# Rework of the output phase's RMS statistics: scaled squares, a ScalarE square root plus reciprocal for the last row blocks, a table warm-up, and a reordered tail

A Trainium2 kernel in Tile, reviewed for correctness before it was run.

## The reference

~~~python
import jax, jax.numpy as jnp
from jax import lax
import numpy as np
D_MODEL = 1024
BATCH = 1
SEQ = 1024
DEPTH = 1
N_META = 16
CHUNK = 128
META_PAD = CHUNK - N_META
RET_HEADS = 4
RET_DK = 128
RET_DV = 256
ATT_HEADS = 8
ATT_GROUPS = 2
ATT_HD = 128
WINDOW = 128
ROPE_THETA = 10000.0
EPS = 1e-6
NEG_INF = -1e30
RET_QK = RET_HEADS * RET_DK
RET_V = RET_HEADS * RET_DV
ATT_Q = ATT_HEADS * ATT_HD
ATT_KV = ATT_GROUPS * ATT_HD
IN_SPLIT = (RET_QK, RET_QK, RET_V, RET_V, ATT_Q, ATT_KV, ATT_KV, ATT_Q, D_MODEL, D_MODEL)
D_IN = 2 * RET_QK + 2 * RET_V + 2 * ATT_Q + 2 * ATT_KV + 2 * D_MODEL
kernel_name = "hybrid_retention_swa_encoder_block"
def _rms_norm(x, w):
    xf = x.astype(jnp.float32)
    y = xf * lax.rsqrt(jnp.mean(xf * xf, axis=-1, keepdims=True) + EPS)
    return (y * w.astype(jnp.float32)).astype(x.dtype)
def _split_in(z):
    parts = []
    start = 0
    for size in IN_SPLIT:
        parts.append(z[..., start:start + size])
        start += size
    return parts
def _rotary(t, pos):
    d = t.shape[-1]
    half = d // 2
    inv = ROPE_THETA ** (-jnp.arange(half, dtype=jnp.float32) * 2.0 / d)
    ang = pos[:, None] * inv[None, :]
    cos = jnp.cos(ang)[None, :, None, :]
    sin = jnp.sin(ang)[None, :, None, :]
    tf = t.astype(jnp.float32)
    t1, t2 = tf[..., :half], tf[..., half:]
    return jnp.concatenate([t1 * cos - t2 * sin, t2 * cos + t1 * sin], axis=-1)
def _pad_front(t):
    return jnp.pad(t, ((0, 0), (META_PAD, 0)) + ((0, 0),) * (t.ndim - 2))
def _retention_direction(q, k, v, log_gamma, strict):
    B, L, H, DK = q.shape
    DV = v.shape[-1]
    nc = L // CHUNK
    q = q.reshape(B, nc, CHUNK, H, DK)
    k = k.reshape(B, nc, CHUNK, H, DK)
    v = v.reshape(B, nc, CHUNK, H, DV)
    idx = jnp.arange(CHUNK, dtype=jnp.float32)
    rel = idx[:, None] - idx[None, :]
    vis = (rel > 0) if strict else (rel >= 0)
    decay = jnp.where(vis[None], jnp.exp(jnp.where(vis, rel, 0.0)[None] * log_gamma[:, None, None]), 0.0)
    s = jnp.einsum("bnihd,bnjhd->bnhij", q, k) * decay[None, None]
    inner = jnp.einsum("bnhij,bnjhv->bnihv", s, v)
    k_decay = jnp.exp((CHUNK - 1 - idx)[:, None] * log_gamma[None, :])
    kv = jnp.einsum("bnjhd,bnjhv->bnhdv", k * k_decay[None, None, :, :, None], v)
    chunk_decay = jnp.exp(CHUNK * log_gamma)[None, :, None, None]
    def step(state, kv_c):
        return chunk_decay * state + kv_c, state
    _, s_prev = lax.scan(step, jnp.zeros((B, H, DK, DV), jnp.float32), jnp.moveaxis(kv, 1, 0))
    s_prev = jnp.moveaxis(s_prev, 0, 1)
    q_decay = jnp.exp((idx + 1.0)[:, None] * log_gamma[None, :])
    cross = jnp.einsum("bnihd,bnhdv->bnihv", q * q_decay[None, None, :, :, None], s_prev)
    return (inner + cross).reshape(B, L, H, DV)
def _bidirectional_retention(q, k, v, log_gamma_f, log_gamma_b):
    fwd = _retention_direction(q, k, v, log_gamma_f, False)
    flip = lambda t: jnp.flip(t, axis=1)
    bwd = flip(_retention_direction(flip(q), flip(k), flip(v), log_gamma_b, True))
    return fwd + bwd
def _windowed_sink_attention(q, k, v, sink):
    B, Lp, H, hd = q.shape
    G = k.shape[2]
    R = H // G
    nb = Lp // CHUNK
    qb = q.reshape(B, nb, CHUNK, G, R, hd)
    def band(t):
        tp = jnp.pad(t, ((0, 0), (CHUNK, CHUNK), (0, 0), (0, 0))).reshape(B, nb + 2, CHUNK, G, hd)
        return jnp.concatenate([tp[:, :-2], tp[:, 1:-1], tp[:, 2:]], axis=2)
    kb, vb = band(k), band(v)
    km, vm = k[:, META_PAD:CHUNK], v[:, META_PAD:CHUNK]
    qpos = jnp.arange(Lp).reshape(nb, CHUNK)
    kpos = (jnp.arange(nb)[:, None] - 1) * CHUNK + jnp.arange(3 * CHUNK)[None, :]
    kp = kpos[:, None, :]
    ok = (jnp.abs(qpos[:, :, None] - kp) <= WINDOW) & (kp >= CHUNK) & (kp < Lp)
    scale = ATT_HD ** -0.5
    s_band = jnp.einsum("bnqgrd,bnkgd->bngrqk", qb, kb) * scale
    s_band = jnp.where(ok[None, :, None, None], s_band, NEG_INF)
    s_meta = jnp.einsum("bnqgrd,bmgd->bngrqm", qb, km) * scale
    s = jnp.concatenate([s_band, s_meta], axis=-1)
    sink_l = sink.astype(jnp.float32).reshape(G, R)[None, None, :, :, None, None]
    m = jnp.maximum(jnp.max(s, axis=-1, keepdims=True), sink_l)
    p = jnp.exp(s - m)
    p = p / (jnp.sum(p, axis=-1, keepdims=True) + jnp.exp(sink_l - m))
    o = (jnp.einsum("bngrqk,bnkgd->bnqgrd", p[..., :3 * CHUNK], vb)
         + jnp.einsum("bngrqm,bmgd->bnqgrd", p[..., 3 * CHUNK:], vm))
    return o.reshape(B, Lp, H, hd)
def _hybrid_layer(h, pre_w, w_in, dec_f, dec_b, ret_nw, w_rb, sink, w_ab, w_o, post_w):
    B, T, _ = h.shape
    u = _rms_norm(h, pre_w)
    z = u @ w_in
    rq, rk, rv, rg, aq, ak, av, ag, gr, ga = _split_in(z)
    pos = jnp.arange(T, dtype=jnp.float32)
    rq = _pad_front(_rotary(rq.reshape(B, T, RET_HEADS, RET_DK), pos))
    rk = _pad_front(_rotary(rk.reshape(B, T, RET_HEADS, RET_DK), pos) * (RET_DK ** -0.5))
    rv = _pad_front(rv.reshape(B, T, RET_HEADS, RET_DV).astype(jnp.float32))
    lg_f = jax.nn.log_sigmoid(dec_f.astype(jnp.float32))
    lg_b = jax.nn.log_sigmoid(dec_b.astype(jnp.float32))
    o_r = _bidirectional_retention(rq, rk, rv, lg_f, lg_b)[:, META_PAD:]
    mu = jnp.mean(o_r, axis=-1, keepdims=True)
    var = jnp.mean(jnp.square(o_r - mu), axis=-1, keepdims=True)
    o_r = ((o_r - mu) * lax.rsqrt(var + EPS)).reshape(B, T, RET_V)
    o_r = o_r * ret_nw.astype(jnp.float32) * jax.nn.silu(rg.astype(jnp.float32))
    y_r = o_r.astype(h.dtype) @ w_rb
    aq = _pad_front(_rotary(aq.reshape(B, T, ATT_HEADS, ATT_HD), pos))
    ak = _pad_front(_rotary(ak.reshape(B, T, ATT_GROUPS, ATT_HD), pos))
    av = _pad_front(av.reshape(B, T, ATT_GROUPS, ATT_HD).astype(jnp.float32))
    o_a = _windowed_sink_attention(aq, ak, av, sink)[:, META_PAD:].reshape(B, T, ATT_Q)
    o_a = o_a * jax.nn.silu(ag.astype(jnp.float32))
    y_a = o_a.astype(h.dtype) @ w_ab
    mix = jax.nn.sigmoid(gr) * y_r + jax.nn.sigmoid(ga) * y_a
    out = mix @ w_o
    return h + _rms_norm(out, post_w)
def setup_inputs(seed: int = 0) -> dict:
    key = jax.random.key(seed)
    ks = jax.random.split(key, 12)
    f32 = jnp.float32
    nrm = jax.random.normal
    base_decay = jnp.log(2.0 ** (5.0 + jnp.arange(RET_HEADS, dtype=f32)) - 1.0)
    return {
        "x": nrm(ks[0], (BATCH, SEQ, D_MODEL), f32),
        "meta_tokens": nrm(ks[1], (N_META, D_MODEL), f32),
        "pre_norm_w": 1.0 + 0.02 * nrm(ks[2], (DEPTH, D_MODEL), f32),
        "w_in": nrm(ks[3], (DEPTH, D_MODEL, D_IN), f32) * D_MODEL ** -0.5,
        "ret_decay_fwd": base_decay[None] + 0.1 * nrm(ks[4], (DEPTH, RET_HEADS), f32),
        "ret_decay_bwd": base_decay[None] + 0.1 * nrm(ks[5], (DEPTH, RET_HEADS), f32),
        "ret_norm_w": 1.0 + 0.02 * nrm(ks[6], (DEPTH, RET_V), f32),
        "w_ret_branch": nrm(ks[7], (DEPTH, RET_V, D_MODEL), f32) * RET_V ** -0.5,
        "attn_sink": 0.5 * nrm(ks[8], (DEPTH, ATT_HEADS), f32),
        "w_attn_branch": nrm(ks[9], (DEPTH, ATT_Q, D_MODEL), f32) * ATT_Q ** -0.5,
        "w_out": nrm(ks[10], (DEPTH, D_MODEL, D_MODEL), f32) * D_MODEL ** -0.5,
        "post_norm_w": 1.0 + 0.02 * nrm(ks[11], (DEPTH, D_MODEL), f32),
    }
def reference(x, meta_tokens, pre_norm_w, w_in, ret_decay_fwd, ret_decay_bwd, ret_norm_w,
              w_ret_branch, attn_sink, w_attn_branch, w_out, post_norm_w):
    B = x.shape[0]
    meta = jnp.broadcast_to(meta_tokens.astype(x.dtype)[None], (B, N_META, x.shape[-1]))
    h = jnp.concatenate([meta, x], axis=1)
    for layer in range(DEPTH):
        h = _hybrid_layer(h, pre_norm_w[layer], w_in[layer], ret_decay_fwd[layer], ret_decay_bwd[layer],
                          ret_norm_w[layer], w_ret_branch[layer], attn_sink[layer], w_attn_branch[layer],
                          w_out[layer], post_norm_w[layer])
    return h[:, N_META:]
_drawn_inputs = setup_inputs
def setup_inputs(seed=0):
    import zlib
    import numpy as np
    out = dict(_drawn_inputs(seed))
    spreads = {}
    factors = {}
    for name, (base, spread) in spreads.items():
        noise = np.random.default_rng([zlib.crc32(name.encode()), seed]).standard_normal(out[name].shape)
        drawn = base * np.exp(spread * noise) if base else spread * noise
        out[name] = __import__('jax').numpy.asarray(drawn.astype(out[name].dtype))
    for name, factor in factors.items():
        out[name] = (out[name] * factor).astype(out[name].dtype)
    return out
~~~

## The kernel before

This version passed the check below.

Parts that the change does not touch are left out, as marked.

~~~python
from contextlib import ExitStack
import concourse.bass as bass
import concourse.tile as tile
from concourse import mybir
from concourse._compat import with_exitstack
F32 = mybir.dt.float32
R = mybir.dt.float32r
AF = mybir.ActivationFunctionType
ALU = mybir.AluOpType
D = 1024
SEQ = 1024
NM = 16
T = NM + SEQ
P = 128
KT = D // P
NB = SEQ // P
NH = 4
EPS = 1e-6
SCALE = 128 ** -0.5
PIECES = [(0, 272), (272, 528), (528, 784), (784, 1040)]
HALVES = [(16, 528), (528, 1040)]
MW = 416
LEFT = 48
FILL = (5, 4, 5, 9, 8, 4, 5, 4, 5, 4, 5, 4, 5, 4, 5, 4, 5, 8, 5, 5, 8, 4, 5, 4, 5, 4, 5, 4, 5, 4, 6)
AHEAD = 36
BETWEEN = 3, 4
PRE = {u: (2, 3) if u > 5 else (2,) for u in range(2, 14)}
U_QK, U_V, U_G = 0, 4, 8
U_AK, U_AV, U_AQ, U_AG = 12, 13, 14, 18
U_GR, U_GA = 22, 26
# ... lines 31 to 33 left out
def block_kernel(ctx: ExitStack, tc: tile.TileContext, x0, xT, x, meta, w_in, w_rb, w_ab, w_out, post_w,
                 rope, tab, out):
    nc = tc.nc
    PSUM = bass.MemoryType.PSUM
    keep = ctx.enter_context(tc.tile_pool(name="keep", bufs=1))
    edge = ctx.enter_context(tc.tile_pool(name="edge", bufs=1, side="right"))
    w_stack = ExitStack()
    wp = w_stack.enter_context(tc.tile_pool(name="wp", bufs=1, side="right"))
    ps = ctx.enter_context(tc.tile_pool(name="ps", bufs=1, reuse_waits="tile", space=PSUM))
    dram = ctx.enter_context(tc.tile_pool(name="dram", bufs=1, space=bass.MemoryType.DRAM))
    banks = {"pj": 3, "p1": 2, "p2": 2, "p3": 1}
    def bank(tag, name):
        return ps.tile([P, 512], F32, tag=tag, bufs=banks[tag], name=name)
    pj, p1, p2, p3 = ((lambda name, tag=tag: bank(tag, name)) for tag in banks)
    oTr_d = dram.tile([KT, P, SEQ], F32, tag="oTr", name="oTr_d")
    oTa_d = dram.tile([KT, P, SEQ], F32, tag="oTa", name="oTa_d")
    rows_d = dram.tile([T], F32, tag="rows", name="rows_d")
    mx_d = dram.tile([KT, P, SEQ], F32, tag="mx", name="mx_d")
    tg_d = dram.tile([2 * KT, P, SEQ], F32, tag="tg", name="tg_d")
    e_d = {(u, p): dram.tile([P, 512], F32, tag=f"e{u}{p}", name=f"e{u}_{p}") for u in PRE for p in PRE[u]}
    xs_d = [dram.tile([4, P, 2, 512], F32, tag=f"xs{i}", name=f"xs{i}") for i in range(2)]
    pre_d = {n: [dram.tile([P, 4, 512], F32, tag=f"pre{n}{s}", name=f"pre{n}{s}") for s in range(2)]
# ... lines 56 to 72 left out
    vec = keep.tile([P, 2 * KT], F32, name="vec")
    nsink = edge.tile([P, 24], F32, name="nsink")[:, 0:4]
    dtab = keep.tile([P, 28], F32, name="dtab")
    rcol = keep.tile([P, 9], F32, name="rcol")
    rbc = keep.tile([P, T], F32, name="rbc")
    rnw = keep.tile([P, KT], F32, name="rnw")
    mhalf = keep.tile([P, 40], F32, name="mhalf")
    nc.vector.memset(mhalf, -0.5)
    def fetch_w(src, u):
        raw = [keep.tile([P, 4, 256], F32, tag="wr", bufs=2, name=f"wr{u}_{s}") for s in range(2)]
# ... lines 83 to 86 left out
    def w_views(u, name, second=True):
        t = wp.tile([P, 2176], R, tag="wb" if second else "wa", bufs=2, name=name)
# ... lines 89 to 116 left out
    big = [keep.tile([P, KT, LEFT + T], R, name=f"big{s}") for s in range(2)]
# ... lines 118 to 127 left out
    xm = wp.tile([P, KT, 32 + NM], R, tag="xm", bufs=1, name="xm")
# ... lines 129 to 153 left out
    ra = ra_stack.enter_context(tc.tile_pool(name="ra", bufs=1, reuse_waits="tile"))
    ident = ra.tile([P, P], F32, name="ident")
    cr = ra.tile([P, T], F32, name="cr")
    sr = ra.tile([P, T], F32, name="sr")
    held = []
    BEHIND = ()
    def rope_late(t, a, b, o, nm):
        n = b - a
        m = ra.tile([P, 512], F32, tag="m", bufs=4, name=f"m_{nm}")
# ... lines 163 to 172 left out
    def rope_evac(t, a, b, o, nm):
        n = b - a
        m1, m2 = (ra.tile([P, 512], F32, tag="m", bufs=4, name=f"m{i}_{nm}") for i in (1, 2))
# ... lines 176 to 180 left out
    ra.tile([P, 48], F32, name="space_d")
    DT = ra.tile([P, NH, P], F32, tag="dt", bufs=1, name="DT")
    tabt = ra.tile([P, MW], F32, tag="tb", bufs=1, name="tabt")
    warm = ra.tile([P, 1], F32, name="warm")
    lg = ra.tile([P, 8], F32, name="lg")
    sumsq, ms, r2 = (ra.tile([P, 9], F32, name=n) for n in ("sumsq", "ms", "r2"))
    qd = ra.tile([P, 2 * NH, NB], F32, name="qd")
    kdr = ra.tile([P, 2 * NH, 9], F32, name="kdr")
    ra.tile([P, 8], F32, name="space_ra")
# ... lines 190 to 218 left out
    def decay_table(hs):
        for h in hs:
            t = ra.tile([P, 3 * P], F32, tag="rw", bufs=1, name=f"dd{h}")[:, 0:P]
# ... lines 222 to 225 left out
    def kp_tile(name, dt=F32):
        return ra.tile([P, 4 * 272 + NM], dt, tag="kp", bufs=2, name=name)
    def kr_tile(name):
        return kp_tile(name)[:, 0:4 * 272].rearrange("p (i e) -> p i e", i=4)
    def evac_qk0(*pieces):
# ... lines 231 to 233 left out
        for i in pieces:
# ... lines 235 to 237 left out
            else:
                o = ra.tile([P, 512], F32, tag="q", bufs=6, name=f"qr0_{i}")
# ... lines 240 to 242 left out
    with tc.tile_pool(name="setup", bufs=1, reuse_waits="tile") as st:
        neg, na, e, e2, s_, ss, acc = (st.tile([P, 8], F32, name=n) for n in (
            "neg", "na", "e", "e2", "s_", "ss", "acc"))
        ecst, ex = (st.tile([P, 32], F32, name=n)[:, 0:28] for n in ("ecst", "ex"))
        head = st.tile([P, 40 + T], F32, name="head")
        dect, idx = head[:, 16:24], head[:, 24:29]
        xr = [head[:, 40:]] + [st.tile([P, T], F32, tag="xr", bufs=KT - 1, name=f"xr{k}") for k in range(1, KT)]
        wt = [], []
        raws = []
        for i in range(2):
            raws.append(keep.tile([P, 4, 256], F32, tag="wr", bufs=2, name=f"wr0_{i}"))
# ... lines 254 to 327 left out
        for c in range(9):
            a, b = cols(c)
            t = st.tile([P, D if c < 6 else T], F32, tag="xn" if c < 6 else "xr", bufs=6 if c < 6 else KT - 1,
# ... lines 331 to 339 left out
        vmeta0 = ra.tile([P, 272], F32, tag="ak", bufs=2, name="vmeta0")[0:NM, 0:256]
        first = [projT(wv0, 0, "pv0_0", vmeta0), projT(wv0, 1, "pv0_1"), projT(wv0, 2, "pv0_2")]
    ra.tile([P, 16], F32, name="space_q")
# ... lines 343 to 356 left out
    def load_mask():
        mask.append(ra.tile([P, MW], F32, tag="tb", bufs=1, name="mask"))
# ... lines 359 to 377 left out
    va = va_stack.enter_context(tc.tile_pool(name="va", bufs=1, reuse_waits="tile"))
    vah = va.tile([P, NB, 256], R, name="vah")
    vm = va.tile([P, 256], R, name="vm")
    vmt = va.tile([NM, 256], F32, name="vmt")
# ... lines 382 to 385 left out
    rp = r_stack.enter_context(tc.tile_pool(name="rp", bufs=1, reuse_waits="tile"))
    rp.tile([P, 48], F32, name="space_v")
    def space(name, n):
        if name not in spaces:
            spaces.append(name)
            rp.tile([P, n], F32, name=name)
    spaces = []
    def gen_qk(h):
# ... lines 394 to 400 left out
        for i, (a, b) in enumerate(HALVES):
            t = yield from proj(w, 0, a, b, f"pq{h}_{i}")
            o = ra.tile([P, 512], F32, tag="q", bufs=6, name=f"qr{h}_{i}")
# ... lines 404 to 407 left out
    def retention(h, fill, begin=lambda: None):
# ... lines 409 to 413 left out
        vmeta = ra.tile([P, 272], F32, tag="ak", bufs=2, name=f"vmeta{h}")[0:NM, 0:256] if h else None
# ... lines 415 to 425 left out
        def stage1(c):
            n = NM if c == 0 else P
            pv = first.pop(0) if first else projT(wv, c, f"pv{h}_{c}", vmeta)
            if c:
                vh = rp.tile([P, 256], R, tag="vh", bufs=4, name=f"vh{h}_{c}")
                vl = rp.tile([P, 256], R, tag="vl", bufs=4, name=f"vl{h}_{c}")
# ... lines 432 to 444 left out
            for d in ("f", "b"):
# ... lines 446 to 457 left out
                a = rp.tile([P, P], R, tag="kh" + d, bufs=2, name=f"kh{d}{h}_{c}")
                b = rp.tile([P, P], R, tag="kl" + d, bufs=2, name=f"kl{d}{h}_{c}")
                nc.scalar.activation(a, tr[:, 0:P], AF.Copy, scale=sc)
                nc.vector.scalar_tensor_tensor(b, tr[:, 0:P], sc, a.bitcast(F32), op0=ALU.mult, op1=ALU.subtract)
                kd[d] = (a, b)
            s = None
            if c > 0:
                sd = rp.tile([P, P], F32, tag="sd", bufs=3, name=f"sd{h}_{c}")
                a = rp.tile([P, P], R, tag="sh", bufs=3, name=f"sh{h}_{c}")
                b = rp.tile([P, P], R, tag="sl", bufs=3, name=f"sl{h}_{c}")
# ... lines 468 to 472 left out
        def split_state(sr_, nm):
            space("space_S", 48)
            a = rp.tile([P, 256], R, tag="Sh", bufs=2, name=f"Sh{nm}")
            b = rp.tile([P, 256], R, tag="Sl", bufs=2, name=f"Sl{nm}")
# ... lines 477 to 479 left out
        def stage2(c):
            n, vh, vl, kd, s = st1.pop(c)
            if c > 0:
# ... lines 483 to 486 left out
                o = op[c - 1]
                nc.scalar.activation(o, pa[:, 0:256], AF.Copy, scale=rcol[:, c:c + 1])
                nc.vector.scalar_tensor_tensor(o, pa[:, 256:512], qdf(h, c), o, op0=ALU.mult, op1=ALU.add)
            if kd:
                pk = p2(f"pkv{h}_{c}")
            if "f" in kd:
# ... lines 493 to 496 left out
                new = rp.tile([P, 256], F32, tag="S", bufs=2, name=f"Sf{h}_{c}")
# ... lines 498 to 510 left out
        kvb = [None] + [rp.tile([P, 256], F32, tag="kvb", bufs=NB - 1, name=f"kvb{h}_{c}") for c in range(1, NB)]
        op = [rp.tile([P, 256], F32, tag="op", bufs=NB, name=f"op{h}_{c}") for c in range(NB)]
        for i in range(2):
            qh.append(rp.tile([P, 512], R, tag="qh", bufs=2, name=f"qh{h}_{i}"))
            ql.append(rp.tile([P, 512], R, tag="ql", bufs=2, name=f"ql{h}_{i}"))
            pool_hi(qh[i], q[i])
            dve_lo(ql[i], q[i], qh[i])
        for c in range(9):
# ... lines 519 to 527 left out
            if h == NH - 1 and c == 2:
                with tc.issue_after(state["vl"]):
                    pre_sums(6)
            if h == NH - 1 and c in (4, 6):
                fill(KT)
            if h == NH - 1 and 1 < c < 6:
                with tc.issue_after(state["vl"]):
                    turn_factors(*PIECES[c - 2])
            if h < NH - 1 and c == 4:
                with tc.issue_after(state["vl"]):
                    decay_table((h + 1,))
                if h == NH - 2:
# ... lines 540 to 544 left out
        def finish(c):
# ... lines 546 to 550 left out
            if c % 2 == 0:
                ost[0] = rp.tile([P, 2, 256], F32, tag="ost", bufs=2, name=f"ost{h}_{c}")
            w0 = P * ((c - 1) % 2)
            for e_ in range(2):
                nc.scalar.activation(ost[0][:, e_, w0:w0 + P], to[:, P * e_:P * e_ + P], AF.Copy,
                                     scale=rnw[:, 2 * h + e_:2 * h + e_ + 1])
            if c % 2 == 1:
                nc.sync.dma_start(
                    oTr_d[2 * h:2 * h + 2, :, P * (c - 1):P * (c + 1)].rearrange("e p t -> p e t"), ost[0])
        for c in range(NB, 0, -1):
            o = op[c - 1]
            if c > 1:
                nxt = kvb[c - 1]
                if c < NB:
                    nxt = rp.tile([P, 256], F32, tag="S", bufs=2, name=f"Sb{h}_{c}")
# ... lines 566 to 573 left out
            bs = rp.tile([P, 6], F32, tag="bs", bufs=2, name=f"bs{h}_{c}")
            mv = rp.tile([P, 2], F32, tag="mv", bufs=2, name=f"mv{h}_{c}")
            rs = rp.tile([P, 1], F32, tag="rs", bufs=2, name=f"rs{h}_{c}")
            nc.vector.bn_stats(bs, o)
            nc.vector.bn_aggr(mv, bs)
            near = nc.vector.tensor_scalar(rs, mv[:, 1:2], EPS, None, op0=ALU.add).ins
            nc.gpsimd.tensor_tensor(rs, rs, mhalf[:, 0:1], ALU.pow)
            state["n", c] = lambda o=o, mv=mv, rs=rs: nc.vector.tensor_scalar(o, o, mv[:, 0:1], rs, op0=ALU.subtract,
                                                                              op1=ALU.mult)
            if c < NB:
                with tc.issue_after(near):
                    state["n", c + 1]()
            if c < 8:
                with ExitStack() as behind:
                    for p in pins:
                        behind.enter_context(tc.issue_after(p))
                    fill(KT)
            if c == 1:
# ... lines 592 to 609 left out
    def split_q(hp, e_, i, js=(0, 1)):
        for j in js:
            at = hp // 2, 2 * i + j
            o = aq[hp][e_, i][:, 256 * j:256 * j + 256].rearrange("p (t q) -> p t q", q=32)
            if at not in aqs:
                aqs[at] = [aw.tile([P, 1024], R, tag=f"aq{t}", bufs=3, name=f"aq{t}{at[0]}_{at[1]}") for t in "hl"], set()
# ... lines 616 to 633 left out
    def gen_aq(hp, i, es=(0, 1)):
# ... lines 635 to 639 left out
        for e_ in es:
            t = yield from proj(wq[hp], P * e_, a, b, f"paq{hp}_{i}{e_}")
            o = ra.tile([P, 512], F32, tag="q", bufs=6, name=f"aq{hp}_{i}{e_}")
            rot = (rope_evac if (hp, i) == (1, 0) or (hp, e_) == (3, 1) else rope_late)(t, a, b, o, f"aq{hp}_{i}{e_}")
            aq[hp][e_, i] = o
            if (hp, i) == (1, 0):
# ... lines 646 to 650 left out
    def keys(g, i, apart=False):
# ... lines 652 to 658 left out
        if apart:
            lowers.append(lower)
        else:
            lower()
# ... lines 663 to 670 left out
    def gen_ak(g, pieces_=range(4)):
        if not wak:
            wak.append(load_w(w_in, U_AK))
        for i in pieces_:
            a, b = PIECES[i]
            t = yield from proj(wak[0], P * g, a, b, f"pak{g}_{i}")
            o = rotated_k[g, i] = ra.tile([P, 272], F32, tag="ak", bufs=2, name=f"akr{g}_{i}")
# ... lines 678 to 685 left out
    SUMS = ("T1", (0, 0), (0, 1), (0, 0)), ("T3", (0, 1), (1, 1), (0, 1)), ("T2", (1, 1), (1, 1), (0, 0)), (
        "T4", (1, 0), (1, 0), (1, 1))
    def sum_fetch(q):
        k, c = q // 2, slice(256 * (q % 2), 256 * (q % 2) + 256)
        for i in range(2):
            xsum[i] = t = ap.tile([P, 2, 256], F32, tag="xs", bufs=2, name=f"xs{i}{q}")
            nc.sync.dma_start(t, xT[4 * i + k, :, NM:T].rearrange("p (j t) -> p j t", j=2)[:, :, c])
    def sum_row(q, part):
        k, c = q // 2, slice(256 * (q % 2), 256 * (q % 2) + 256)
        if not part:
            for i, t in xsum.items():
                nc.scalar.activation(t, t, AF.Copy, scale=vec[:, 4 * i + k:4 * i + k + 1])
        x = {(i, j): t[:, j] for i, t in xsum.items() for j in range(2)}
        for _, o, a, b in SUMS[2 * part:2 * part + 2]:
# ... lines 700 to 709 left out
    def pre_split(k, i, behind):
        n, o, a, b = SUMS[i]
        x = w[k]
        with tc.issue_after(behind):
            nc.vector.tensor_tensor(x[o], x[a], x[b], ALU.subtract)
        h, l = (stage(f"w{n}{k}{e_}", s, R) for s, e_ in enumerate("hl"))
# ... lines 716 to 723 left out
    def pre_fetch(u, spare=False):
        n = P * len(PRE[u])
        if spare:
            t = wp.tile([P, 2176], R, tag="wa", bufs=2, name=f"we{u}").bitcast(F32)
            raw = [t[:, 1024 * j:1024 * j + 1024].rearrange("p (k e) -> p k e", k=4) for j in range(2)]
        else:
            raw = [keep.tile([P, 4, 256], F32, tag="wr", bufs=2, name=f"we{u}_{j}") for j in range(len(PRE[u]))]
# ... lines 731 to 744 left out
    def pre_parts(u):
# ... lines 746 to 748 left out
        dve_lo(l, t[:, :, 0:n], h)
        parts[u] = h, l
    def gen_pre(u):
        if u not in parts:
            if u not in fetched_w:
                pre_fetch(u)
                pre_sums(u)
            pre_parts(u)
        h, l = parts.pop(u)
        for p in PRE[u]:
            b = pj(f"pe{u}_{p}")
            m = slice(P * (p - 2), P * (p - 1))
            c = slice(NM + 512 * (p - 2), NM + 512 * (p - 1))
            for k in range(4):
                mm3(b, h[:, k, m], l[:, k, m], xh[4 + k][:, c], xl[4 + k][:, c], k == 0, k == 3, True)
                if k < 3:
                    yield
            o = ra.tile([P, 512], F32, tag="m", bufs=4, name=f"e{u}_{p}")
# ... lines 767 to 781 left out
    def all_pre():
        for u in PRE:
            yield from gen_pre(u)
    pre, fetched_w, parts = all_pre(), {}, {}
    softmax, last = [], {}
    def marks(*names):
        return [last[m] for m in names if m in last]
    with tc.issue_after(normed):
        evac_qk0(2)
        decay_table((0,))
        evac_qk0(3, 5)
    heads, drains = [], []
    def begin_head(h):
        works = ([gen_qk(h + 1), pieces(pre, (4, 4, 8)[h])] if h < 3 else
                 [gen_ak(0), pieces(pre, 8), last_keys(), gen_aq(0, 0)])
        fill, drain = filler(works)
        drains.append(drain)
        heads.append(retention(h, fill, (lambda: begin_head(h + 1)) if h < 3 else lambda: None))
        next(heads[h])
    with tc.issue_after(normed):
        nc.vector.tensor_tensor(qd, rcol[:, 1:9].unsqueeze(1).to_broadcast([P, 2 * NH, NB]),
                                dtab[:, 8:16].unsqueeze(2).to_broadcast([P, 2 * NH, NB]), ALU.mult)
    with tc.issue_after(rotated):
        begin_head(0)
        for h in range(NH):
            next(heads[h], None)
            drains[h]()
    val = [ra.tile([P, 512], R, tag="q", bufs=6, name=f"val{b}") for b in range(NB // 2)]
    def low_value(b):
        return val[b // 2][:, 256 * (b % 2):256 * (b % 2) + 256]
    def gen_av():
        w = load_w(w_in, U_AV)
        for c in range(9):
            mt = None if c else vmt
            t = projT(w, c, f"pav{c}", mt, {NB - 1: lambda: [last["to"]], NB: turn_last}.get(c))
            if c == 0:
                nc.scalar.activation(mt, mt, AF.Copy, scale=rcol[0:NM, 0:1])
                nc.vector.tensor_copy(vm[0:NM], mt)
                dve_lo(mt.bitcast(R), mt, vm[0:NM])
            else:
                if c == NB:
                    yield
                nc.scalar.activation(vah[:, c - 1], t[:, 0:256], AF.Copy, scale=rcol[:, c:c + 1])
                nc.vector.scalar_tensor_tensor(low_value(c - 1), t[:, 0:256], rcol[:, c:c + 1],
                                               vah[:, c - 1].bitcast(F32), op0=ALU.mult, op1=ALU.subtract)
# ... lines 827 to 841 left out
    r_stack.close()
    half = [slice(NM, NM + 512), slice(NM + 512, T)]
    B = {n: [big[s][:, 4 * i:4 * i + 4, LEFT + half[j].start:LEFT + half[j].stop] for s in range(2)]
         for n, i, j in (("B11", 0, 0), ("T1", 0, 1), ("B21", 1, 0), ("B22", 1, 1))}
    PROD = {1: ("A11", "B11"), 2: ("A12", "B21"), 3: ("S4", "B22"), 4: ("A22", "T4"), 5: ("S1", "T1"),
# ... lines 847 to 853 left out
    POST = {2: (0, 0), 7: (1, 1), 3: (0, 1), 4: (1, 0)}
    final = "o", 3, 4
    sub, mul, add = ALU.subtract, ALU.mult, ALU.add
    def stage(name, j=0, dt=F32):
        return (yp if j else lp).tile([P, 512], dt, tag=f"sg{int(j)}", bufs=8 if j else 7, name=name)
    def gtile(name):
        return gp.tile([P, 512], F32, tag="g", bufs=6, name=name)
# ... lines 861 to 864 left out
    class Phase:
# ... lines 866 to 876 left out
        def raw_tile(self, u, j):
            t = (lp if u % 2 else keep).tile([P, 4, 256], F32, tag="wr", bufs=2, name=f"wr{self.nm}{u}_{j}")
            self.raw[u, j] = t
            return t
        def split(self, u, p, src):
            h, l = (lp.tile([P, 4, P], R, tag=t, bufs=LEAD, name=f"{t}{self.nm}{u}_{p}") for t in ("lh", "ll"))
# ... lines 883 to 885 left out
        def prepare(self, u, p):
# ... lines 887 to 901 left out
            elif p == 7:
                t = lp.tile([P, 4, P], F32, tag="st", bufs=3, name=f"st{self.nm}{u}S3")
                g(t, self.block(u, "A11"), self.block(u, "A21"), sub)
                self.split(u, 7, t)
            elif p == 5:
                t = self.s[u] = lp.tile([P, 4, P], F32, tag="st", bufs=3, name=f"st{self.nm}{u}S")
                g(t, self.block(u, "A21"), self.block(u, "A22"), add)
                self.split(u, 5, t)
                g(t, t, self.block(u, "A11"), sub)
            elif p == 6:
                t = self.s[u]
                self.split(u, 6, t)
                if u in self.early or 3 in self.pre.get(u, ()):
                    del self.s[u]
                else:
                    g(t, self.block(u, "A12"), t, sub)
            elif u in self.early:
                t = lp.tile([P, 4, P], F32, tag="st", bufs=3, name=f"st{self.nm}{u}S4")
# ... lines 920 to 925 left out
        def product(self, u, p):
            if (self.nm, u, p) == final:
                return self.last_product(u, p)
            st = self.u.setdefault(u, {})
            at = {1: "X", 6: "X", 7: "W" if u in self.apart else "X", 5: "Y", 3: "V" if u in self.early or (self.nm, u) == final[:2] else "Y", 2: "Z",
                  4: "W" if u in self.apart else "X"}[p]
            new = at not in st
# ... lines 933 to 941 left out
        def last_product(self, u, p):
            h, l = self.ops.pop((u, p))
            o = self.u[u]["u3"]
            for a in (0, 256):
                t = bank(free.pop(0), f"b{self.nm}{u}_{p}_{a}")
                s = slice(a, a + 256)
                for k in range(4):
                    (bh, _), (bl, _) = (right(PROD[p][1], e_, k) for e_ in range(2))
                    if k == 3:
                        c = slice(a // 64, a // 64 + 4)
                        mm3(t[:, 0:256].rearrange("p (a c) -> p a c", a=4), h[:, k], l[:, k], bh[:, c], bl[:, c],
                            False, True)
# ... lines 954 to 958 left out
        def combine(self, u, p, st):
            def new(tag):
                return (lp if tag == "c1" else yp).tile([P, 512], F32, tag=tag, bufs=2, name=f"{tag}{self.nm}{u}")
# ... lines 962 to 967 left out
            def done(at):
                free.append(st[at][1])
            apart, early = u in self.apart, u in self.early
            if p == 1:
                copy("c1")
                e = self.e.pop((u, 2), None)
                if e is not None:
                    nc.vector.tensor_tensor(st["c1"], st["c1"], e, add)
                    self.post(u, 0, 0, st["c1"])
            elif p == 6 and (u, 3) in self.e:
                st["u2"] = new("u2")
                plus(st["u2"], self.e.pop((u, 3)), "X")
                self.post(u, 0, 1, plus(st["u2"], st["u2"], "Y"))
            elif p == 2:
                self.post(u, 0, 0, plus(st["c1"], st["c1"], "Z"))
                done("Z")
            elif p == 6:
                copy("u2")
                if (self.nm, u) == final[:2]:
# ... lines 987 to 990 left out
                if early:
                    plus(st["u2"], st["u2"], "V")
                    done("V")
                    self.post(u, 0, 1, plus(st["u2"], st["u2"], "Y"))
            elif p == 7 and not apart:
                copy("u3")
                if (self.nm, u) == final[:2]:
                    done("X")
            elif p == 3 and (self.nm, u) == final[:2]:
                self.post(u, 0, 1, plus(st["u2"], st["u2"], "V"))
                done("V")
            elif p == 3 and not early:
                self.post(u, 0, 1, plus(new("c5") if apart else st["u2"], st["u2"], "Y"))
                done("Y")
            elif p == 4 and apart:
                self.post(u, 1, 0, plus(st["u2"], st["u2"], "W"))
                done("W")
            elif p == 4:
                self.post(u, 1, 0, st["X"][0], new("c5"))
                done("X")
            if "u3" in st and "Y" in st and "c22" not in st:
                st["c22"] = plus(new("c5") if (self.nm, u) == final[:2] else st["u3"], st["u3"], "Y")
                self.post(u, 1, 1, st["c22"])
                if early or 3 in self.pre.get(u, ()) or (self.nm, u) == final[:2]:
                    done("Y")
    LEAD = 6
    ORDER = (1, 5, 6, 2, 7, 3, 4)
# ... lines 1018 to 1022 left out
    def get_pre(n):
        for s in range(2):
            m = B[n][s].shape[1]
            nc.sync.dma_start(B[n][s].bitcast(F32), pre_d[n][s][:, 0:m])
            if m < 4:
# ... lines 1028 to 1035 left out
    def refill(nm, src):
# ... lines 1037 to 1057 left out
        def step(at, n, f):
            for k, j in enumerate(n):
                at.setdefault(j, []).append(lambda k=k: f(k))
        def behind(f):
            def g(k):
                with tc.issue_after(ahead[0]):
                    f(k)
            return g
# ... lines 1066 to 1081 left out
        step(at, (-1, 0, 1, 3), minus((0, 1), (1, 0), (0, 1)))
        at[0].append(load(1, 0, (3,)))
        step(at, (0, 1, 2, 4), behind(split("T3", 0, 0)))
        step(at, (4, 5, 6, 7), behind(split("B22", 1, 1)))
        step(at, (7, 8, 9, 10), behind(split("T4", 0, 1)))
        return at
    def run(phases):
# ... lines 1089 to 1095 left out
        for u in (0, 1):
            hooks.setdefault(len(jobs) - len(ph_o.seq) - 11, []).insert(u, lambda u=u: ph_o.block(u, "A11"))
        for k, at in enumerate((16, 27, 46, 58)):
            hooks[at] = [lambda k=k: pre_load(k, act_src(w_out))]
# ... lines 1100 to 1126 left out
    def z_post(u, i, j, o, to=None):
        s = slice(512 * j, 512 * j + 512)
        to = o if to is None else to
        nc.vector.tensor_tensor(to, o, rbc[:, half[j]], mul)
        while late:
            late.pop()()
        if u >= 8:
            nc.scalar.activation(to, to, AF.Tanh, scale=0.5)
            nc.sync.dma_start(tg_d[2 * (u - 8) + i, :, s], to)
            return
# ... lines 1137 to 1140 left out
        def gated():
            nc.vector.tensor_tensor(to, to, v, mul)
            nc.sync.dma_start(d, to)
        late.append(gated)
    def kept(br, u, j):
        return br and j and u > 1
    def y_fetch(br):
        def fetch(u, i, j):
            s = slice(512 * j, 512 * j + 512)
            g = gtile(f"tg{br}_{u}{i}{j}")
            nc.sync.dma_start(g, tg_d[KT * br + 2 * u + i, :, s])
# ... lines 1152 to 1157 left out
    def y_post(br):
        def post(u, i, j, o, to=None):
            s = slice(512 * j, 512 * j + 512)
            to = o if to is None else to
            g, m = fetched.pop((br, u, i, j))
            nc.vector.scalar_tensor_tensor(to, g, 1.0, o, op0=ALU.add, op1=ALU.mult)
            d = mx_d[2 * u + i, :, s]
            if m is not None:
                for b in range(2):
                    if (b, 1) not in ph_o.raw:
                        ph_o.raw_tile(b, 1)
                    v = slice(256 * b, 256 * b + 256)
                    nc.vector.tensor_tensor(ph_o.raw[b, 1][:, 2 * (u - 2) + i, :], to[:, v], m[:, v], ALU.add)
            elif br:
                nc.gpsimd.dma_start(d, to, accum_op=ALU.add)
            else:
                nc.sync.dma_start(d, to)
        return post
    pw = rbc[:, 0:D]
    rows, xres = {}, {}
    def o_head():
        nc.sync.dma_start(pw, post_w.partition_broadcast(P))
        nc.vector.tensor_scalar(pw, pw, 0.5, None, op0=mul)
    def o_load(t, u, j):
        asked[:] = [nc.sync.dma_start(
            t, mx_d[4 * j:4 * j + 4, :, 256 * (u ^ 2):256 * (u ^ 2) + 256].rearrange("k p t -> p k t")).ins]
    def o_post(u, i, j, o, to=None):
        if not rows:
            o_head()
        r = 2 * (u ^ 2) + i
        s = slice(512 * j, 512 * j + 512)
        if r not in rows:
            rows[r] = (gp.tile([P, 3], F32, tag="ms2", bufs=4, name=f"ms2_{r}"), [], [])
            if u == 3:
                xres[i] = (lp if i else keep).tile([P, 4, 256], F32, tag="wr", bufs=2, name=f"xres{i}")
                xres[i] = xres[i].rearrange("p a b -> p (a b)")
                nc.sync.dma_start(xres[i], x[P * r:P * r + P])
        m2, parts, _ = rows[r]
        square(r, m2, j, o)
        to = o if to is None else to
        if u == 3:
            if not i:
                nc.vector.tensor_tensor(to, o, pw[:, s], mul)
            o = xres[i]
        parts.append((s, to, o))
        if len(parts) == 2:
            o_out(r)
    def square(r, m2, c, o):
        m1 = rows[r][2]
        jk = gtile(f"jk{r}_{c}")
        nc.scalar.activation(jk[:, 0:o.shape[1]], o, AF.Square, accum_out=m2[:, c:c + 1])
        if not m1:
            m1.append(gp.tile([P, 1], F32, tag="ms1", bufs=4, name=f"ms1_{r}"))
            nc.vector.tensor_scalar(m1[0], m2[:, c:c + 1], 0.25 / D, EPS, op0=ALU.mult, op1=ALU.add)
        else:
            nc.vector.scalar_tensor_tensor(m1[0], m2[:, c:c + 1], 0.25 / D, m1[0], op0=ALU.mult, op1=ALU.add)
    def o_out(r):
        m2, parts, (m1,) = rows[r]
        nc.gpsimd.tensor_tensor(m1, m1, mhalf[:, 0:1], ALU.pow)
        for s, to, o in parts:
            if r in (2, 3):
                nc.vector.scalar_tensor_tensor(to, to, m1, o[:, s], op0=ALU.mult, op1=ALU.add)
                nc.sync.dma_start(out[P * r:P * r + P, s], to)
                continue
            nc.vector.scalar_tensor_tensor(to, o, m1, pw[:, s], op0=ALU.mult, op1=ALU.mult)
            nc.gpsimd.dma_start(out[P * r:P * r + P, s], to, accum_op=ALU.add)
    def o_tail(o, a):
        m2, parts, _ = rows[3]
        s = slice(a, a + 256)
        square(3, m2, 2 * (a // 256), o[:, s])
        scaled = nc.vector.tensor_tensor(o[:, s], o[:, s], pw[:, s], mul).ins
        if a:
            with tc.issue_after(scaled):
                for c, t, _ in parts:
                    nc.vector.tensor_tensor(t, t, pw[:, c], mul)
            parts.append((slice(0, 512), o, xres[1]))
            o_out(3)
    seq = [(u, p) for p in (1, 7, 5, 6, 2, 3, 4) for u in (0, 1)]
    seq += [(2, 1), (2, 5), (3, 1), (2, 6), (3, 5), (2, 2), (2, 7), (3, 6), (2, 4), (2, 3), (3, 2), (3, 3), (3, 7),
            (3, 4)]
    ph_o = Phase("o", seq, o_load, o_post, apart=(0, 1))
    steps = run([(Phase("z", sequence(16, (1, 3, 2, 5, 6, 7, 4)), w_loader(w_in, gates), z_post, z_fetch,
                        early=(0, 1), pre=PRE),
                  act_src(oTr_d)),
                 (Phase("r", sequence(4), w_loader(w_rb), y_post(0), y_fetch(0)), act_src(oTa_d)),
                 (Phase("a", sequence(4), w_loader(w_ab), y_post(1), y_fetch(1)), act_src(w_out)),
                 (ph_o, None)])
    a_stack = ExitStack()
    aw = w_stack.enter_context(tc.tile_pool(name="aw", bufs=1, reuse_waits="tile", side="right"))
    ap = a_stack.enter_context(tc.tile_pool(name="ap", bufs=1, reuse_waits="tile"))
    ap.tile([P, 48], F32, name="space_p")
    raw = [wp.tile([P, 384], F32, tag="xm", bufs=1, name="raw0"), ra.tile([P, 3 * P], F32, tag="rw", bufs=1, name="raw1")]
    mix = ra.tile([P, 4, P], R, tag="dt", bufs=1, name="mix")
    weights = [None] * 4
    MAIN, LAST, MARK = (1, 386, 32, 432), (305, 690, 336, 736), (338, 691, 0, 368)
    HALF = ((273, 354), (626, 707)), ((0, 96), (368, 464))
    def lay_weights():
        for i in range(4):
            n, zero = ((707, ((305, 338), (354, 386))), (737, ((16, 31), (336, 368), (384, 432))))[i % 2]
            weights[i] = ap.tile([P, n], F32, name=f"p{i}")
            for a, b in zero:
                nc.vector.memset(weights[i][:, a:b], 0.0)
        ap.tile([P, 32], F32, name="space_t")
    def mixed(k):
        g, n, y = chunks[k]
        c = slice(P * g, P * g + P)
        to_, low = mix.bitcast(F32), vmt
        if not n:
# ... lines 1266 to 1269 left out
        if 0 <= b < NB:
            to, of = (slice(32, 96), slice(64, 128)) if y else (slice(0, 64), slice(0, 64))
            for s, t in enumerate((vah[:, b], low_value(b))):
                nc.sync.dma_start(to_[to, 2 * y + s], t[of, c].bitcast(F32))
    chunks = [(g, n, y) for g in range(2) for n in range(NB) for y in range(2)]
    def attention():
# ... lines 1276 to 1286 left out
        def stage1(g, n, y):
            kh, kl = kT[g]
            ends = g and (n, y) >= (NB - 1, 0)
            nm_ = aw.tile([P, 2], F32, tag="nm", bufs=3, name=f"nm{g}_{n}{y}")
            den = aw.tile([P, 2], F32, tag="den", bufs=3, name=f"den{g}_{n}{y}")
            pp = weights[2 * (n % 2) + y]
            for hp in (2 * g, 2 * g + 1):
                for e_ in range(2):
                    if (g, n // 2) not in aqs or (hp, e_) not in aqs[g, n // 2][1]:
                        split_q(hp, e_, n // 4, (n // 2 % 2,))
            sides = []
            for side in range(2):
# ... lines 1299 to 1310 left out
                last["exp"] = nc.scalar.activation(pp[:, w0 - o:w0 - o + 1 + wid], r[:, 0:1 + wid], AF.Exp,
                                                   scale=-1.0, bias=nm_[:, side:side + 1],
                                                   accum_out=den[:, side:side + 1]).ins
                sides.append((wid, w0, own, m, MARK[x_]))
            with tc.issue_after(scored):
                while lowers:
                    lowers.pop(0)()
            last["sum"] = nc.vector.reciprocal(den, den).ins
            softmax.append(last["sum"])
            for side, (wid, w0, _, _, _) in enumerate(sides):
                v = pp[:, w0:w0 + wid]
                if ends:
                    softmax.append(nc.scalar.activation(v, v, AF.Copy, scale=den[:, side:side + 1]).ins)
                else:
                    nc.gpsimd.tensor_scalar(v, v, den[:, side:side + 1], 1.0, op0=ALU.mult, op1=ALU.mult)
            for side, (_, w0, _, m, to) in enumerate(sides):
                if ends:
                    softmax.append(nc.scalar.copy(pp[:, to:to + NM], pp[:, w0 + m:w0 + m + NM]).ins)
                else:
                    last["scaled"] = pool_hi(pp[:, to:to + NM], pp[:, w0 + m:w0 + m + NM])
            own = [w0 + own for _, w0, own, _, _ in sides]
            full = [(n, own)]
            if not y and n:
                full.insert(0, (n - 1, (1, 354)))
            if y and n < NB - 1:
                full.append((n + 1, (240, 608)))
            rows = 16 if (n, y) in ((0, 1), (NB - 1, 0)) else 96 if y else 81
            half = [MARK[2 * y + side] if rows == 16 else HALF[y][side][0] for side in range(2)]
            st1[g, n, y] = (full, rows, half)
        def stage2(g, n, y):
# ... lines 1341 to 1350 left out
            ah, al = (ap.tile([P, 512], R, tag=f"pa{t}", bufs=1, name=f"pa{t}{g}_{n}{y}")[:, 0:w] for t in "hl")
            bh_, bl_ = (ap.tile([P, 256], R, tag=f"pb{t}", bufs=1, name=f"pb{t}{g}_{n}{y}")[0:rows] for t in "hl")
# ... lines 1353 to 1358 left out
        def stage3(g, n, y):
            full, rows, bh_, bl_ = st2.pop((g, n, y))
            c = slice(P * g, P * g + P)
            po = p3(f"po{g}_{n}{y}")
            for j, (b, h_, l_) in enumerate(full):
# ... lines 1364 to 1366 left out
            if not y:
                oa[0] = ap.tile([P, 4, P], F32, tag="oa", bufs=2, name=f"oa{g}_{n}")
# ... lines 1369 to 1414 left out
    BEGUN = {1: [(sum_fetch, 0)], 4: [(pre_fetch, 7)], 10: [(sum_row, 0, 0)], 11: [(sum_row, 0, 1)],
# ... lines 1416 to 1440 left out
    def x_to_out(r):
        with tc.issue_after(last["xs"]):
            nc.sync.dma_start(out[P * r:P * r + 2 * P], x[P * r:P * r + 2 * P])
    del wak[:]
# ... lines 1445 to 1447 left out
    lp = ctx.enter_context(tc.tile_pool(name="lp", bufs=1, reuse_waits="tile", side="right"))
    with tc.issue_after(softmax[-4]), tc.issue_after(softmax[-1]):
        next(steps)
    next(i)
# ... lines 1452 to 1461 left out
    yp, gp, yt = (ctx.enter_context(tc.tile_pool(name=n, bufs=1, reuse_waits="tile")) for n in ("yp", "gp", "yt"))
    for n in ("T2", "T3", "T4"):
        B[n] = [yt.tile([P, 3 if n == "T4" else 4, 512], R, name=f"{n}{s}")[:, :, :] for s in range(2)]
# ... lines 1465 to 1485 left out
def arrange(inputs):
# ... lines 1487 to 1489 left out
    def units(w, order):
        n = w.shape[1]
        w = w.reshape(KT, P, n // P, P)[:, :, order]
        return con(w.reshape(KT, P, n // 256, 256).transpose(2, 1, 0, 3))
# ... lines 1494 to 1501 left out
    small = [i["pre_norm_w"][0].reshape(KT, P).T, i["ret_norm_w"][0].reshape(KT, P).T, np.tile(dec, (P, 1)), idx,
# ... lines 1503 to 1517 left out
_OUT = ((SEQ, D), "float32")
def kernel(**inputs):
# ... lines 1520 to 1524 left out
    for name, a in arrange(inputs).items():
        arrays[f"in_{name}_dram"] = a
        args.append(nc.dram_tensor(f"in_{name}_dram", a.shape, mybir.dt.from_np(a.dtype), kind="ExternalInput").ap())
    args.append(nc.dram_tensor("out_0_dram", _OUT[0], mybir.dt.from_np(np.dtype(_OUT[1])), kind="ExternalOutput").ap())
# ... lines 1529 to 1533 left out
~~~

## The change

The change shortens the serial tail of the output projection. The 0.25/D factor moves into the Square activation's scale, so the partial sums need only a plain add. For the row blocks finished last, the GpSimd `pow` is replaced by a ScalarE Sqrt with a bias operand and a VectorE reciprocal, and a dummy Sqrt in `o_head` pulls the table load forward. The post-norm multiply of the last block's finished half moves to GpSimd and runs one tail step earlier.

~~~diff
--- before.py
+++ after.py
@@ -1177,8 +1177,9 @@
     rows, xres = {}, {}
     def o_head():
         nc.sync.dma_start(pw, post_w.partition_broadcast(P))
         nc.vector.tensor_scalar(pw, pw, 0.5, None, op0=mul)
+        nc.scalar.activation(warm, warm, AF.Sqrt)
     def o_load(t, u, j):
         asked[:] = [nc.sync.dma_start(
             t, mx_d[4 * j:4 * j + 4, :, 256 * (u ^ 2):256 * (u ^ 2) + 256].rearrange("k p t -> p k t")).ins]
     def o_post(u, i, j, o, to=None):
@@ -1204,17 +1205,21 @@
             o_out(r)
     def square(r, m2, c, o):
         m1 = rows[r][2]
         jk = gtile(f"jk{r}_{c}")
-        nc.scalar.activation(jk[:, 0:o.shape[1]], o, AF.Square, accum_out=m2[:, c:c + 1])
+        nc.scalar.activation(jk[:, 0:o.shape[1]], o, AF.Square, scale=0.5 / D ** 0.5, accum_out=m2[:, c:c + 1])
         if not m1:
             m1.append(gp.tile([P, 1], F32, tag="ms1", bufs=4, name=f"ms1_{r}"))
-            nc.vector.tensor_scalar(m1[0], m2[:, c:c + 1], 0.25 / D, EPS, op0=ALU.mult, op1=ALU.add)
+            nc.vector.tensor_scalar(m1[0], m2[:, c:c + 1], EPS, None, op0=ALU.add)
+        elif r == 2 or (r, c) == (3, 2):
+            nc.scalar.activation(m1[0], m2[:, c:c + 1], AF.Sqrt, bias=m1[0])
+            nc.vector.reciprocal(m1[0], m1[0])
         else:
-            nc.vector.scalar_tensor_tensor(m1[0], m2[:, c:c + 1], 0.25 / D, m1[0], op0=ALU.mult, op1=ALU.add)
+            nc.vector.tensor_tensor(m1[0], m2[:, c:c + 1], m1[0], ALU.add)
     def o_out(r):
         m2, parts, (m1,) = rows[r]
-        nc.gpsimd.tensor_tensor(m1, m1, mhalf[:, 0:1], ALU.pow)
+        if r < 2:
+            nc.gpsimd.tensor_tensor(m1, m1, mhalf[:, 0:1], ALU.pow)
         for s, to, o in parts:
             if r in (2, 3):
                 nc.vector.scalar_tensor_tensor(to, to, m1, o[:, s], op0=ALU.mult, op1=ALU.add)
                 nc.sync.dma_start(out[P * r:P * r + P, s], to)
@@ -1226,13 +1231,13 @@
         s = slice(a, a + 256)
         square(3, m2, 2 * (a // 256), o[:, s])
         scaled = nc.vector.tensor_tensor(o[:, s], o[:, s], pw[:, s], mul).ins
         if a:
-            with tc.issue_after(scaled):
-                for c, t, _ in parts:
-                    nc.vector.tensor_tensor(t, t, pw[:, c], mul)
-            parts.append((slice(0, 512), o, xres[1]))
+            parts.insert(0, (slice(0, 512), o, xres[1]))
             o_out(3)
+        else:
+            for c, t, _ in parts:
+                nc.gpsimd.tensor_tensor(t, t, pw[:, c], mul)
     seq = [(u, p) for p in (1, 7, 5, 6, 2, 3, 4) for u in (0, 1)]
     seq += [(2, 1), (2, 5), (3, 1), (2, 6), (3, 5), (2, 2), (2, 7), (3, 6), (2, 4), (2, 3), (3, 2), (3, 3), (3, 7),
             (3, 4)]
     ph_o = Phase("o", seq, o_load, o_post, apart=(0, 1))
~~~

## The check

The check is the build for the chip, then a run in the instruction-level simulator with its race detector on. The run must end, and the outputs must be finite and agree with the reference within bounds. The ways it can end:

A. it passes
B. a data race: two accesses to the same memory (SBUF, PSUM or DRAM) that nothing orders, a PSUM bank conflict among them
C. a semaphore race: a wait that different increments can meet, or an increment or clear that is not ordered with a wait and can change what the wait sees
D. deadlock or hang: instructions wait on each other for ever, whether the build finds the cycle, the simulator stops, or the run times out
E. NaN or inf turns up in an output or on the way
F. wrong values: finite, but they differ from the reference by more than the check allows
G. a read of memory that was never written or still holds another tile's data, or an access out of bounds
H. the build refuses the kernel: no space, an operand or instruction that the hardware rules do not allow, or a check of the builder such as low-precision accumulation
I. the chip stops the program with an error

## The review, before the run

**Which row blocks exist.** `o_post` computes `r = 2 * (u ^ 2) + i`. `seq` runs u = 0, 1, 2, 3 with i in {0, 1}:
- u=0 gives r = 4, 5.
- u=1 gives r = 6, 7.
- u=2 gives r = 0, 1.
- u=3 gives r = 2, 3.

All eight blocks of 128 rows pass through `square` and `o_out`. In time order they are 4–7, then 0–1, then 2–3.

**Who takes the inverse root of `m1`.** Before, `o_out` ran the GpSimd `pow` with `mhalf` for every r. Now there are two paths.
- In `square`, `elif r == 2 or (r, c) == (3, 2)` does Sqrt and reciprocal. This covers r = 2 and r = 3.
- In `o_out`, `if r < 2:` does the pow. This covers r = 0 and r = 1.

For r = 4, 5, 6, 7 the second `square` call takes the `else` branch and leaves `m1 = mean square + EPS`. `o_out` then skips the pow. `scalar_tensor_tensor(to, o, m1, pw[:, s], ...)` multiplies by the mean square instead of its inverse root. The guard reads as "blocks before 2", but blocks 4–7 come earlier in time with larger indices.

**Size of the error.** The group-normalised retention output has variance 1. silu of a unit normal has mean square about 0.36, and sigmoid squared has mean about 0.29. The attention branch adds little, so the true `out` has mean square near 0.1. The needed factor is about 3.1 and the applied one about 0.1. On output rows 512–1023 the post-norm term, of rms near 1, shrinks to about 3 percent. This is finite and far outside any sensible bound.

**Lifetime of `warm`.** `o_head` now touches `warm`, allocated from `ra` under its own `ra_stack`. `yp`, `gp` and `yt` need about 84 KiB and `lp` about 56 KiB, beside roughly 80 KiB of `keep`. The 46 KiB or so of `ra` cannot still be open, so its closing must be in omitted lines. A late access to a tile of a closed pool could tangle slot releases. The Sqrt depends only on `warm` itself, so the scheduler can also hoist it before the space is reused. This is the second risk.

**Checked and found sound:**
- Scale: `(0.5 / D ** 0.5)` squared is 0.25/D, matching the old factor. EPS is added once, on the first call.
- r = 2: two `square` calls, c = 0 and 1. The second does Sqrt with `bias=m1[0]` and the reciprocal before `o_out(2)`.
- r = 3: c = 1 comes from product 7's `c22`, then c = 0 and c = 2 from `o_tail`. Only c = 2 takes the root, so all three partial sums are in.
- Sqrt inputs are positive. The ScalarE page of the Trainium skill (Activation LUTs) measures sqrt error in tens of ULP, which is harmless here. That page also says the compiler back end inserts table loads, so mixing Square, Tanh and Sqrt costs time only.
- Tail: at a = 0, `parts` of row 3 holds only the j = 1 half. GpSimd scales it by `pw[:, c]` once, and `parts.insert(0, ...)` adds the other half later. Each half is multiplied by `pw` exactly once.
- That GpSimd operand is the `c22` SBUF tile, not PSUM. Tile orders the earlier Square read and the later VectorE read.
- No new PSUM bank, tag or DMA is introduced. The accumulating DMAs into `out` are unchanged.

The least trusted place is `if r < 2:` in `o_out`, followed by the reuse of `warm`.

Chances: A 3%, B 2%, C 1%, D 4%, E 2%, F 73%, G 6%, H 8%, I 1%.

Forecast: F

## The result

The version gave wrong values.

~~~text
output 0 (1, 1024, 1024): relative error 4.829e-01 (under 2e-2 is asked for); farthest at (0, 987, 532): -1.6507145166397095 for 3.0112175941467285
~~~

## The repair

A later version passed the same check. Against the failing version:

~~~diff
--- before.py
+++ after.py
@@ -1168,19 +1168,19 @@
                         ph_o.raw_tile(b, 1)
                     v = slice(256 * b, 256 * b + 256)
                     nc.vector.tensor_tensor(ph_o.raw[b, 1][:, 2 * (u - 2) + i, :], to[:, v], m[:, v], ALU.add)
             elif br:
                 nc.gpsimd.dma_start(d, to, accum_op=ALU.add)
             else:
                 nc.sync.dma_start(d, to)
         return post
     pw = rbc[:, 0:D]
-    rows, xres = {}, {}
+    rows, xres, scaled = {}, {}, []
     def o_head():
         nc.sync.dma_start(pw, post_w.partition_broadcast(P))
         nc.vector.tensor_scalar(pw, pw, 0.5, None, op0=mul)
         nc.scalar.activation(warm, warm, AF.Sqrt)
     def o_load(t, u, j):
         asked[:] = [nc.sync.dma_start(
             t, mx_d[4 * j:4 * j + 4, :, 256 * (u ^ 2):256 * (u ^ 2) + 256].rearrange("k p t -> p k t")).ins]
     def o_post(u, i, j, o, to=None):
         if not rows:
@@ -1211,34 +1211,36 @@
             m1.append(gp.tile([P, 1], F32, tag="ms1", bufs=4, name=f"ms1_{r}"))
             nc.vector.tensor_scalar(m1[0], m2[:, c:c + 1], EPS, None, op0=ALU.add)
         elif r == 2 or (r, c) == (3, 2):
             nc.scalar.activation(m1[0], m2[:, c:c + 1], AF.Sqrt, bias=m1[0])
             nc.vector.reciprocal(m1[0], m1[0])
         else:
             nc.vector.tensor_tensor(m1[0], m2[:, c:c + 1], m1[0], ALU.add)
     def o_out(r):
         m2, parts, (m1,) = rows[r]
-        if r < 2:
+        if r not in (2, 3):
             nc.gpsimd.tensor_tensor(m1, m1, mhalf[:, 0:1], ALU.pow)
         for s, to, o in parts:
             if r in (2, 3):
                 nc.vector.scalar_tensor_tensor(to, to, m1, o[:, s], op0=ALU.mult, op1=ALU.add)
                 nc.sync.dma_start(out[P * r:P * r + P, s], to)
                 continue
             nc.vector.scalar_tensor_tensor(to, o, m1, pw[:, s], op0=ALU.mult, op1=ALU.mult)
             nc.gpsimd.dma_start(out[P * r:P * r + P, s], to, accum_op=ALU.add)
     def o_tail(o, a):
         m2, parts, _ = rows[3]
         s = slice(a, a + 256)
         square(3, m2, 2 * (a // 256), o[:, s])
-        scaled = nc.vector.tensor_tensor(o[:, s], o[:, s], pw[:, s], mul).ins
+        if not a:
+            scaled.append(gtile("scaled"))
+        nc.vector.tensor_tensor(scaled[0][:, s], o[:, s], pw[:, s], mul)
         if a:
-            parts.insert(0, (slice(0, 512), o, xres[1]))
+            parts.insert(0, (slice(0, 512), scaled[0], xres[1]))
             o_out(3)
         else:
             for c, t, _ in parts:
                 nc.gpsimd.tensor_tensor(t, t, pw[:, c], mul)
     seq = [(u, p) for p in (1, 7, 5, 6, 2, 3, 4) for u in (0, 1)]
     seq += [(2, 1), (2, 5), (3, 1), (2, 6), (3, 5), (2, 2), (2, 7), (3, 6), (2, 4), (2, 3), (3, 2), (3, 3), (3, 7),
             (3, 4)]
     ph_o = Phase("o", seq, o_load, o_post, apart=(0, 1))
     steps = run([(Phase("z", sequence(16, (1, 3, 2, 5, 6, 7, 4)), w_loader(w_in, gates), z_post, z_fetch,
~~~

## Which parts matter

Each of these was run through the same check:

- only the part of the repair at lines 1177 to 1177 (from `rows, xres = {}, {}`) of the failing version: gave wrong values, as before
- only the part of the repair at lines 1220 to 1220 (from `if r < 2:`) of the failing version: passed the check

## Why

The fault is the guard in `o_out`:

`if r < 2:`
`    nc.gpsimd.tensor_tensor(m1, m1, mhalf[:, 0:1], ALU.pow)`

Before the change, this `pow` with exponent -0.5 ran for every row block. It turned mean square plus `EPS` into the inverse root. The change moved that step into `square` for some blocks, with `elif r == 2 or (r, c) == (3, 2):`, which takes Sqrt and reciprocal. That covers r = 2 and r = 3. The guard `r < 2` covers r = 0 and r = 1.

Row blocks are numbered by `r = 2 * (u ^ 2) + i`, so u = 0 and u = 1 give r = 4, 5, 6 and 7. On their second `square` call these fall into the `else` branch, which only adds the second partial sum. `o_out` then skips the `pow`. So `m1` still holds mean square plus `EPS` when `nc.vector.scalar_tensor_tensor(to, o, m1, pw[:, s], op0=ALU.mult, op1=ALU.mult)` multiplies by it. The result is accumulated into `out`, where `x_to_out` copies the rows of `x`. Everything stays finite.

Let v be the mean square of the true projection. The code should multiply by v^-0.5 and multiplies by v, so the post-norm term shrinks by v^1.5. With v near 0.1 that is about 0.03, and rows 512 to 1023 are left almost equal to `x`.

If the reported figure is a ratio of norms, which the message does not state, both terms of the output have rms near 1 and half the rows lose about 0.97 of one term. That gives 0.97 × sqrt(0.5) / sqrt(2), about 0.48. The tool printed 4.829e-01. Its farthest point, row 987, lies in block 7 (rows 896 to 1023), one of the four blocks with no root.

The repair line that matters is `if r not in (2, 3):`. It gives the `pow` to every block that `square` has not already finished: 0, 1 and 4 to 7. Run alone, it passed the check. It cures the arithmetic and does not merely quiet the check, since each block now gets exactly one inverse root.

The edit to `rows, xres, scaled = {}, {}, []` was run alone and gave wrong values as before; by itself it only defines a list that nothing uses. The new `scaled` tile in `o_tail` was not run alone, but the guard passed without it. It writes the product with `pw` to a separate tile, so the multiply no longer overwrites the `o` columns that Square reads. It has no part in this fault.

The passing run with only the guard changed also kept the dummy Sqrt on `warm`, the scaled Square, the Sqrt and reciprocal for blocks 2 and 3, and the GpSimd multiplies in `o_tail`. None of these stopped the check from passing.

The evidence does not give the error per row block, and v was estimated, not printed.

## On a chip

Yes: the chip would run the same instructions and write the same wrong rows 512 to 1023, with no error raised by the arithmetic itself. This rests on the code, since the missing `pow` is a branch taken in Python when the kernel is built; no chip run is shown.

## The review in hindsight

The review named the cause and chose the right letter. The deciding step was listing the blocks that `r = 2 * (u ^ 2) + i` yields, "All eight blocks of 128 rows pass through `square` and `o_out`", and then checking each against the two places that now take the root. That left 4 to 7 with neither.

Its size estimate also fits. If the reported figure is a ratio of norms, a term shrunk "to about 3 percent" on half the rows predicts an error near 0.48, and the tool reported 4.829e-01.

The second risk, reuse of `warm`, did not come about: the version with only the guard repaired kept that Sqrt and passed. The review wrote that `ra` "cannot still be open" from a rough tally of pool sizes. The lines shown do not print the close of `ra`, and this risk carried only a small share of the chances.

## What to carry to other kernels

When a step that ran for every index is split between two places, list every value the index takes and mark which place handles it; each value must be handled exactly once. Take the values from the index formula and not from the order of processing, because with a formula such as `2 * (u ^ 2) + i` the blocks that come first can carry the larger numbers. A skipped root or normalisation can leave finite values, as here; then no error is raised, and it takes reading the code or a comparison with the reference to show it.
